# A change to a kernel

A Trainium2 kernel in Tile. Each change is traced through the code before it is run; then its result is given, and at the end why.

## The inputs

From the reference program:

~~~python
D_MODEL = 1024
BATCH = 1
SEQ = 1024
DEPTH = 2
GRID_W = 64
CTX_LEN = 256
N_MIXERS = 2
EPS = 1e-6
CHUNK = 128
A_WIDTH = 2 * D_MODEL
A_GROUPS = 8
A_GROUP_DIM = A_WIDTH // A_GROUPS
HEAD_DIM = 64
N_HEADS = D_MODEL // HEAD_DIM
N_KV_HEADS = 4
Q_PER_KV = N_HEADS // N_KV_HEADS
WINDOW = 128
BLOCK = 128
ROPE_THETA = 10000.0
N_FREQ = HEAD_DIM // 4
QKV_DIM = (N_HEADS + 2 * N_KV_HEADS) * HEAD_DIM
FFN_DIM = 2816
CONV_W = 3
N_LAYERS_A = (DEPTH + 1) // 2
N_LAYERS_B = DEPTH // 2
kernel_name = "hybrid_gmlp_swa_convglu_dit"
_drawn_inputs = setup_inputs
def setup_inputs(seed: int = 0) -> dict:
    key = jax.random.key(seed)
    ks = jax.random.split(key, 24)
    n = lambda k, shape: jax.random.normal(k, shape, jnp.float32)
    D, E, F = D_MODEL, A_WIDTH, FFN_DIM
    return {
        "x": n(ks[0], (BATCH, SEQ, D)),
        "c": n(ks[1], (BATCH, D)),
        "ctx": n(ks[2], (BATCH, CTX_LEN, D)),
        "c_ctx": n(ks[3], (D,)),
        "ada_w": n(ks[4], (DEPTH, D, 6 * D)) * (0.5 * D ** -0.5),
        "ada_b": n(ks[5], (DEPTH, 6 * D)) * 0.01,
        "norm_g": 1.0 + 0.05 * n(ks[6], (DEPTH, 4, D)),
        "a_w_in": n(ks[7], (N_LAYERS_A, D, 2 * E)) * D ** -0.5,
        "a_ln_g": 1.0 + 0.05 * n(ks[8], (N_LAYERS_A, E)),
        "a_ln_b": 0.02 * n(ks[9], (N_LAYERS_A, E)),
        "a_w_s": n(ks[10], (N_LAYERS_A, A_GROUPS, CHUNK, CHUNK)) * CHUNK ** -0.5,
        "a_b_s": 1.0 + 0.05 * n(ks[11], (N_LAYERS_A, A_GROUPS, CHUNK)),
        "a_w_out": n(ks[12], (N_LAYERS_A, E, D)) * E ** -0.5,
        "b_w_qkv": n(ks[13], (N_LAYERS_B, D, QKV_DIM)) * D ** -0.5,
        "b_b_qkv": 0.02 * n(ks[14], (N_LAYERS_B, QKV_DIM)),
        "b_sink": n(ks[15], (N_LAYERS_B, N_HEADS)),
        "b_w_o": n(ks[16], (N_LAYERS_B, N_HEADS * HEAD_DIM, D)) * (N_HEADS * HEAD_DIM) ** -0.5,
        "f_w_up": n(ks[17], (DEPTH, D, 2 * F)) * D ** -0.5,
        "f_conv_w": n(ks[18], (DEPTH, CONV_W, F)) * CONV_W ** -0.5,
        "f_conv_b": 0.02 * n(ks[19], (DEPTH, F)),
        "f_w_down": n(ks[20], (DEPTH, F, D)) * F ** -0.5,
    }
def setup_inputs(seed=0):
    import zlib
    import numpy as np
    out = dict(_drawn_inputs(seed))
    spreads = {}
    factors = {'a_ln_g': 5.141, 'a_ln_b': 8.0, 'a_b_s': 5.321, 'b_sink': 8.0, 'f_conv_b': 7.998}
    for name, (base, spread) in spreads.items():
        noise = np.random.default_rng([zlib.crc32(name.encode()), seed]).standard_normal(out[name].shape)
        drawn = base * np.exp(spread * noise) if base else spread * noise
        out[name] = __import__('jax').numpy.asarray(drawn.astype(out[name].dtype))
    for name, factor in factors.items():
        out[name] = (out[name] * factor).astype(out[name].dtype)
    return out
~~~

## The kernel

This version passes the check below. Parts that the changes do not touch are left out, as marked.

~~~python
from contextlib import ExitStack
import numpy as np
import concourse.bass as bass
import concourse.tile as tile
from concourse import mybir
from concourse.masks import make_identity
from concourse._compat import with_exitstack
F32 = mybir.dt.float32
F32R = mybir.dt.float32r
AF = mybir.ActivationFunctionType
ALU = mybir.AluOpType
P = 128
D = 1024
KD = D // P
SEQ = 1024
CTX = 256
E = 2048
FFN = 2816
NF = FFN // P
EPS = 1e-6
# ... lines 21 to 31 left out
):
# ... lines 33 to 45 left out
    V, S, G, T = Engine(nc.vector, "V"), Engine(nc.scalar, "S"), Engine(nc.gpsimd, "G"), Engine(nc.tensor, "T")
    Q = Engine(nc.sync, "Q")
    const = ctx.enter_context(tc.tile_pool(name="const", bufs=1))
    sb = ctx.enter_context(tc.tile_pool(name="sb", bufs=1))
    stage_pool = {}
    def open_pool(name):
        if stage_pool:
            stage_pool.pop("guard").__exit__(None, None, None)
        stage_pool["guard"] = tc.tile_pool(name=name, bufs=1, reuse_waits="tile")
        stage_pool["pool"] = stage_pool["guard"].__enter__()
    open_pool("mix")
    ps = ctx.enter_context(tc.tile_pool(name="ps", bufs=1, space=bass.MemoryType.PSUM))
    dr = ctx.enter_context(tc.tile_pool(name="dr", bufs=1, space=bass.MemoryType.DRAM))
    uid = [0]
    def nm(s):
        uid[0] += 1
        return f"{s}_{uid[0]}"
    def t_raw():
        return sb.tile([P, 1024], F32, name=nm("raw"), tag="raw", bufs=3)
    def t_row(dt=F32, shape=(P, 1024)):
        return sb.tile(list(shape), dt, name=nm("row"), tag="row", bufs=10)
    def t_tmp(shape=(P, 648), dt=F32):
        return stage_pool["pool"].tile(list(shape), dt, name=nm("tmp"), tag="tmp", bufs=8)
    def t_big(shape, dt=F32R):
        return stage_pool["pool"].tile(list(shape), dt, name=nm("big"), tag="big", bufs=8)
    def t_act(shape=(P, 2, 644), dt=F32R):
        return stage_pool["pool"].tile(list(shape), dt, name=nm("act"), tag="act", bufs=6)
    def t_y(shape=(P, 5, 1024), dt=F32):
# ... lines 74 to 76 left out
    def t_gate():
        return sb.tile([P, 1024], F32, name=nm("gate"), tag="gate", bufs=2)
    def t_sm(w=2):
        return sb.tile([P, w], F32, name=nm("sm"), tag="sm", bufs=24)
    def t_w(tag, dt=F32R, shape=(P, 1024)):
        return sb.tile(list(shape), dt, name=nm(tag), tag=tag, bufs=4)
    def psA(shape=(P, 2, 512)):
        return ps.tile(list(shape), F32, name=nm("psA"), tag="psA", bufs=2)
    def psB(shape=(P, 512)):
        return ps.tile(list(shape), F32, name=nm("psB"), tag="psB", bufs=4)
    def wsplit(dview, a):
        raw = t_raw()
        Q.dma_start(raw.rearrange("p (a b) -> p a b", a=a), dview)
        hi, lo = t_w("wh"), t_w("wl")
# ... lines 91 to 97 left out
    def mm3(p, wh, wl, xh, xl, first, last):
        T.matmul(p, wh, xh, start=first, stop=False)
        T.matmul(p, wh, xl, start=False, stop=False)
        T.matmul(p, wl, xh, start=False, stop=last)
    vec = lambda v: v.rearrange("(k p) -> k p", p=P)
    def load_rows(dviews):
        R = sum(v.shape[0] for v in dviews)
# ... lines 105 to 110 left out
    def cols_of(rows, R, name, wide=False):
        p = psA((P, P)) if wide else psB((P, P))
        T.transpose(out=p[:, :R], in_=rows[:R, :], identity=ident[:R, :R])
        cols = const.tile([P, R], F32, name=name)
        V.tensor_copy(cols, p[:, :R])
        return cols
    ident = const.tile([P, P], F32, name="ident")
    make_identity(nc, ident)
    ones_r = const.tile([P, P], F32R, name="ones")
# ... lines 120 to 122 left out
    ones = ones_r.bitcast(F32)
    mhalf = const.tile([P, 1], F32, name="mhalf")
# ... lines 125 to 133 left out
    def mod_cols(l, m, s):
        if (l, m) not in slots:
            slots[(l, m)] = len(slots)
        return modc[:, slots[(l, m)], s, :]
    def finish_cols(l, m, s, p, ks):
        dst = mod_cols(l, m, s)[:, ks]
        V.tensor_tensor(out=dst, in0=p, in1=abcols[:, 48 * l + 8 * m:48 * l + 8 * m + 8][:, ks], op=ALU.add)
        if m in (1, 4):
# ... lines 142 to 149 stand in the diff
            for s, acc in zip(streams, accs):
                cc = ccols[:, 8 * s + k:8 * s + k + 1]
                if k == 0:
                    V.tensor_scalar(out=acc, in0=raw, scalar1=cc, scalar2=None, op0=ALU.mult)
# ... lines 154 to 195 stand in the diff
            yield from g
    def step(gen, n=1):
        for _ in range(n):
            next(gen, None)
    xs = [None] + [dr.tile([10 * P, D], F32, name=f"xs{i}") for i in range(1, 4)]
    xT = [dr.tile([P, KD, 10 * P], F32, name=f"xT{i}") for i in range(4)]
    vscr = [dr.tile([5 * P, E], F32, name=f"vscr{i}") for i in range(2)]
# ... lines 203 to 209 stand in the diff
            return x_in[0, t * P:(t + 1) * P, :] if t < 8 else ctx_in[0, (t - 8) * P:(t - 7) * P, :]
        return xs[stage][t * P:(t + 1) * P, :]
    nrst = [0]
    def rstd_of(src, spare=None):
        if spare is None:
            junk = t_tmp((P, 1024), mybir.dt.bfloat16)
        else:
            junk = spare.bitcast(mybir.dt.bfloat16)[:, 0:1024]
        r = rstT[:, nrst[0]:nrst[0] + 1]
        nrst[0] += 1
        ss = t_sm(1)
        S.activation(junk, src, AF.Square, accum_out=ss)
        G.tensor_scalar(out=ss, in0=ss, scalar1=1.0 / D, scalar2=EPS, op0=ALU.mult, op1=ALU.add)
        G.tensor_tensor(out=r, in0=ss, in1=mhalf, op=ALU.pow)
        return r
    def normed(src, dst, spare=None):
        r = rstd_of(src, spare)
        G.tensor_scalar(out=dst, in0=src, scalar1=r, scalar2=0.0, op0=ALU.mult, op1=ALU.add)
    def flip(stage, t, xn, wide=False, mod=None):
        xt = t_row(shape=(P, KD, P))
        pw = psA((P, KD, P)) if wide else None
        pq = [pw[:, 4 * q:4 * q + 4, :] if wide else psB((P, 4, P)) for q in range(2)]
# ... lines 232 to 238 stand in the diff
        S.dma_start(xT[stage][:, :, t * P:(t + 1) * P], xt)
        return xt
    def hk(hb, z, k):
        if (z, k // 2) not in hb:
            hb[z, k // 2] = t_big((P, 2, 648))
        return hb[z, k // 2][:, k % 2, :]
    def build(hb, stage, l, mi, segs, zeros, W):
# ... lines 246 to 267 left out
    def halo(hb, xt, l, mi, c, col):
        tm = t_sm(KD)
        V.tensor_tensor(out=tm, in0=xt[:, :, c], in1=mod_cols(l, mi + 1, 0), op=ALU.mult)
        V.tensor_tensor(out=tm, in0=tm, in1=mod_cols(l, mi, 0), op=ALU.add)
        for q in range(KD // 2):
            V.tensor_copy(hb[0, q][:, :, col], tm[:, 2 * q:2 * q + 2])
            V.tensor_sub(hb[1, q][:, :, col], tm[:, 2 * q:2 * q + 2], hb[0, q][:, :, col])
    def up_cols(p, w, hb, c0, hw, halves=(0, 1)):
        wh, wl = w
        for k in range(KD):
            for i, (a, z) in enumerate(((wh, 0), (wh, 1), (wl, 0))):
                b = hk(hb, z, k)
                for h in halves:
                    T.matmul(p[:, h, :hw], a[:, k, :], b[:, c0 + h * hw:c0 + (h + 1) * hw],
                             start=(k == 0 and i == 0), stop=(k == KD - 1 and i == 2))
    def wo_steps():
# ... lines 284 to 290 stand in the diff
                eng.dma_start(woscr[:, k, :, z, :].rearrange("h p n -> p h n"),
                              w.bitcast(F32).rearrange("p (h n) -> p h n", h=2))
            yield
    active, mode = [], {"wide": False}
    def tick():
        for gen in list(active):
            if next(gen, 1):
                active.remove(gen)
    def flushes(wide=False):
        while active:
            mode["wide"] = wide
            tick()
            mode["wide"] = False
            yield
    def gated(p, gate, y, part, junk):
        ss = t_sm(1)
        S.activation(junk, p, AF.Square, accum_out=ss)
        V.tensor_tensor(out=y, in0=p, in1=gate, op=ALU.mult)
        G.tensor_scalar(out=ss, in0=ss, scalar1=1.0 / D, scalar2=part, op0=ALU.mult, op1=ALU.add)
        return ss
    def late_norm(stage, t, banks, gate, mod, on_flip):
        xr = t_row()
        Q.dma_start(xr, src_row(stage, t))
        y = t_row()
        ss = EPS
        for h in range(2):
            hs = slice(h * 512, (h + 1) * 512)
            ss = gated(banks[h], gate[:, hs], y[:, hs], ss, y.bitcast(mybir.dt.bfloat16)[:, 1024 * h:1024 * h + 512])
        yield 0
        r = t_sm(1)
        G.tensor_tensor(out=r, in0=ss, in1=mhalf, op=ALU.pow)
        V.scalar_tensor_tensor(out=xr, in0=y, scalar=r, in1=xr, op0=ALU.mult, op1=ALU.add)
        yield 0
        normed(xr, y, y)
        S.dma_start(xs[stage + 1][t * P:(t + 1) * P, :], xr)
        yield 0
        xt = flip(stage + 1, t, y, mode["wide"], mod)
        on_flip(t, xt)
# ... lines 329 to 335 stand in the diff
            tc.keep_in_program_order(scaled)
        V.tensor_tensor(out=xr, in0=xr, in1=y, op=ALU.add)
        yield 0
        normed(xr, y, y if spare else None)
        S.dma_start(xs[stage + 1][t * P:(t + 1) * P, :], xr)
        yield 0
        yield 0
        xt = flip(stage + 1, t, y, mode["wide"], mod)
        if on_flip:
            on_flip(t, xt)
    def lazy_y():
        box = []
        def y():
            if not box:
                box.append(t_y())
            return box[0]
        return y
    def down_group(w, f0, nf, acts, joff, y, first, order, last=None, build=iter(()), mids=()):
# ... lines 354 to 359 left out
        part = {}
# ... lines 361 to 386 left out
        else:
            for i in lead:
                mms(0, i, range(lead[i]))
        for h in range(2):
            for n, i in enumerate(order):
                one(h, i, lead.get(i, 0) if h == 0 else 0)
# ... lines 393 to 405 stand in the diff
    LAT, MIX = [0, 1, 2, 3, 4], [5, 6, 7, 8, 9]
    hb0 = {}
    xn0 = t_y()
    pins.update("VSTQ")
    pA0 = psA()
    pl0 = [psB() for _ in range(4)] + [pA0[:, 0, :]]
# ... lines 412 to 441 left out
        def finish(self):
            k0, nk = self.k0, self.nk
            p = pts[k0][:, 1, 256:256 + 2 * nk]
            for s in (1, 0):
                finish_cols(0, s, 0, p[:, s * nk:(s + 1) * nk], slice(k0, k0 + nk))
# ... lines 447 to 453 left out
        hi, lo = t_w("wh"), t_w("wl")
# ... lines 455 to 458 left out
        raw, hi, lo = raws.pop((nb, u))
# ... lines 460 to 467 left out
        gg, sh = mod_cols(0, 1, 0)[:, k:k + 1], mod_cols(0, 0, 0)[:, k:k + 1]
# ... lines 469 to 475 left out
        wh, wl = w0[0, k // 2]
# ... lines 477 to 482 left out
        T.transpose(out=p, in_=rows[:R, :], identity=ident[:R, :R])
# ... lines 484 to 498 left out
        V.tensor_scalar(out=xn0[:, i, :], in0=xn0[:, i, :], scalar1=r, scalar2=None, op0=ALU.mult)
# ... lines 500 to 591 left out
    cols = {}
# ... lines 593 to 604 left out
    def prep_ws():
        wt = t_row()
        Q.dma_start(wt.rearrange("p (g q) -> p g q", g=8), w_s[0].rearrange("g p q -> p g q"))
        bb = t_row()
# ... lines 609 to 615 left out
        for q in range(2):
            wq = wst[:, 512 * q:512 * q + 512].rearrange("p (g q) -> p g q", g=4)
            S.copy(wsc[q][:, :, 0, :], wq)
            V.tensor_sub(wsc[q][:, :, 1, :], wq, wsc[q][:, :, 0, :])
        yield
        p = psA((P, 8, P))
        for q in range(2):
            T.matmul(p[:, 4 * q:4 * q + 4, :], ones, wst[:, 512 * q:512 * q + 512], start=True, stop=True)
        for f in range(16):
            V.scalar_tensor_tensor(out=Bs[f // 8][:, f % 8, :], in0=p[:, f // 2, :],
# ... lines 626 to 633 stand in the diff
        else:
            nxt = w_rows(w_in[0], 0, E)
        for nb in range(4):
            if nb or not head:
                pA = psA()
                pl = [psB() for _ in range(4)] + [pA[:, 0, :]]
            for u in range(4 if nb or not head else 0):
                wh, wl = nxt
                if u < 3:
                    nxt = w_rows(w_in[0], (u + 1) * 256, E + nb * 512)
                elif nb < 3:
                    nxt = w_rows(w_in[0], 0, E + (nb + 1) * 512)
                else:
                    nxt = w_cols(w_in[0], 0)
                for k in range(2):
                    kk = 2 * u + k
                    for i in range(5):
                        hs = slice(i * P, (i + 1) * P)
# ... lines 652 to 664 left out
        G.tensor_scalar(out=rs, in0=mv[:, :, 1], scalar1=EPS, scalar2=None, op0=ALU.add)
        G.tensor_tensor(out=rs, in0=rs, in1=mhalf.to_broadcast([P, 5]), op=ALU.pow)
        V.scalar_tensor_tensor(out=nmr, in0=mv[:, :, 0], scalar=-1.0, in1=rs, op0=ALU.mult, op1=ALU.mult)
# ... lines 668 to 689 left out
        def s_part(f, wide=False):
# ... lines 691 to 721 left out
        def group(g, last=None, build=iter(()), mids=()):
            f0, n = groups[g]
            down_group(w_out[0], f0, n, [acts[m] for m in range(f0 // 2, (f0 + n) // 2)], joff, y, g == 0, order,
                       last, build, mids)
# ... lines 726 to 730 left out
        for f in range(16):
            if f + 2 < 16:
                u_part(f + 2)
            if f in (3, 7, 11):
                group((f - 3) // 4)
            if f < 14:
                s_part(f)
            if f + 2 < 16:
# ... lines 739 to 745 stand in the diff
        bw = nb // nbh
        halves = tuple(range(nbh))
        order = list(range(len(tiles)))
        y = lazy_y()
        groups = [4, 4, 4, 4, 6]
        pend = []
        f = 0
        cw = cols["cw", l]
# ... lines 754 to 778 left out
        for gi, gn in enumerate(groups):
            acts, f0 = [], f
            for fi in range(gn):
                ab(f, fi, acts)
                f += 1
                step(extra, n_extra)
                if fi == 0 and pend:
                    pend.pop()()
            if gi < len(groups) - 1:
                pend.append(lambda f0=f0, gn=gn, acts=acts, gi=gi:
# ... lines 789 to 808 stand in the diff
            S.copy(dst[0], src)
            V.tensor_sub(dst[1], src, dst[0])
        A21 = [t_row(F32R, (P, 2, 2, 256)) for c in range(2)] if n0 else None
        def combine(g):
            for c in range(2):
                tt = [t_row(shape=(P, 2, 512)) for _ in range(2)]
                for q in range(2):
                    Q.dma_start(tt[q], xT[stage][:, 4 * q + 2 * c:4 * q + 2 * c + 2, g * 512:(g + 1) * 512])
                yield
                (a11, a21), (a12, a22) = [(t[:, :, 0:256], t[:, :, 256:512]) for t in tt]
                uw = [t_row(shape=(P, 2, 2, 256)) for _ in range(2)]
                s1, s2, s3, s4 = [t[:, i] for t in uw for i in range(2)]
# ... lines 821 to 826 stand in the diff
                    split_into([A21[c][:, z] for z in range(2)], a21)
                put("a22", a22)
                yield
                G.tensor_tensor(out=s1, in0=a21, in1=a22, op=ALU.add)
                V.tensor_tensor(out=s2, in0=s1, in1=a11, op=ALU.subtract)
                put("s2", s2)
                G.tensor_tensor(out=s3, in0=a11, in1=a21, op=ALU.subtract)
# ... lines 834 to 842 stand in the diff
                    both = xt[:, 4 * q + 2 * c:4 * q + 2 * c + 2, 0:1].to_broadcast([P, 2, 2])
                    V.tensor_copy(HL[n, c][0][:, :, 0:2], both)
                    V.tensor_sub(HL[n, c][1][:, :, 0:2], both, HL[n, c][0][:, :, 0:2])
        def weights(f, out, plain):
            wa, wb = t_raw(), t_raw()
            for w, col in ((wa, f * P), (wb, FFN + f * P)):
                Q.dma_start(w.rearrange("p (a b) -> p a b", a=KD),
                            w_up[l][:, col:col + P].rearrange("(k p) n -> p k n", p=P))
            def pair(*parts):
                hi, lo = t_w("wh"), t_w("wl")
# ... lines 853 to 882 left out
        ahead = {}
        def conv_gate(f, a, N, b, where):
            c = t_row()[:, 0:N]
            S.activation(c, a[:, 1:1 + N], AF.Identity, bias=cb[:, f:f + 1], scale=cw[:, NF + f:NF + f + 1])
            V.scalar_tensor_tensor(out=c, in0=a[:, 0:N], scalar=cw[:, f:f + 1], in1=c, op0=ALU.mult, op1=ALU.add)
            V.scalar_tensor_tensor(out=c, in0=a[:, 2:2 + N], scalar=cw[:, 2 * NF + f:2 * NF + f + 1], in1=c,
                                   op0=ALU.mult, op1=ALU.add)
            S.activation(c, c, AF.Gelu_apprx_tanh)
            cv = c.rearrange("p (h n) -> p h n", n=256) if len(b.shape) == 3 else c
            V.tensor_tensor(out=cv, in0=cv, in1=b, op=ALU.mult)
            Q.dma_start(actd[f, :, where:where + N], c)
        def next_weights(nxt):
            W = ahead.pop("W")
# ... lines 896 to 902 stand in the diff
            Y, Y2 = pY[:, 0, :], pY[:, 1, :]
            for pair_, half in ((("b11", "b21"), X), (("b12", "b22"), Y)):
                for q in range(2):
                    for k in range(4):
                        wh, wl = (W[pair_[q]][z][:, k, :] for z in range(2))
                        c, kk = k // 2, k % 2
                        first = HL["a11" if q == 0 else "a12", c]
                        second = [A21[c][:, z] for z in range(2)] if q == 0 else [t[:, :, 0:256] for t in HL["a22", c]]
                        lead = 2 if half is X else 0
                        for out, src, lo, n in ((half[:, 0:256 + lead], first, 2 - lead, 256 + lead),
                                                ((X2 if half is X else Y2)[:, 0:256], second, 0, 256)):
                            st, sp = q == 0 and k == 0, q == 1 and k == 3
# ... lines 915 to 929 left out
        def up(f, groups, nxt):
# ... lines 931 to 943 left out
            N = 512 * ng
# ... lines 945 to 948 left out
            X, Y, Z = psB(), psB(), psB()
# ... lines 950 to 971 left out
            else:
                G.tensor_copy(a[:, 0:1], keep[:, f:f + 1])
            G.memset(a[:, 1 + N:2 + N], 0.0)
            step(more)
            product(Z, "s4", "b22", False)
            V.tensor_tensor(out=b2, in0=b2, in1=wide(s5), op=ALU.add)
            V.tensor_tensor(out=b1, in0=wide(Z[:, 0:n]), in1=b1, op=ALU.add)
            step(more)
            product(Y, "a22", "t4", False)
# ... lines 981 to 1026 stand in the diff
            banks = [pair[i // 2][:, i % 2, :] for i in range(4)] + [psB() for _ in range(4)]
            ws, hls = {}, {}
            def step_(n, i):
                (ah, al), (wh, wl) = hls[n], ws[n]
                tk = slice(i * P, (i + 1) * P)
                mm3(banks[i], ah[:, tk], al[:, tk], wh, wl, n == 0, n == NF - 1)
            def fetch(n):
                hls[n] = act_hl(ks[n])
                if n % 2 == 0:
                    raw = t_raw()
                    for j in range(2):
                        Q.dma_start(raw[:, j * 512:(j + 1) * 512],
                                    w_down[l][ks[n + j] * P:(ks[n + j] + 1) * P, h * 512:(h + 1) * 512])
                    hi, lo = t_w("wh"), t_w("wl")
                    split_into((hi, lo), raw)
                    for j in range(2):
                        ws[n + j] = hi[:, j * 512:(j + 1) * 512], lo[:, j * 512:(j + 1) * 512]
            nk = NF - NL if h == 1 else NF
            for n in range(nk):
# ... lines 1046 to 1051 stand in the diff
                for n in range(nk, NF):
# ... lines 1053 to 1069 stand in the diff
    def flip0():
        xr = {}
        for n in range(len(MIX) + 1):
            if n < len(MIX):
                xr[n] = t_row()
                Q.dma_start(xr[n], src_row(0, MIX[n]))
                normed(xr[n], xr[n])
            if n >= 1:
                flip(0, MIX[n - 1], xr[n - 1], True)
            yield
    def pre_b0():
        hold["h"] = {}
        return build(hold["h"], 0, 0, 0, [(0, 5 * P, 3 * P), (3 * P, SEQ, 256)], [], 640)
# ... lines 1083 to 1107 stand in the diff
    Q.dma_start(bqk, b_qkv[0, 0:1024].partition_broadcast(P))
    bkv = t_tmp((P, 512))
    Q.dma_start(bkv, b_qkv[0, 1024:1536].partition_broadcast(P))
    kst = [t_act((P, 5, 256), F32) for _ in range(2)]
    def rope_apply(dst, src, t, nh, scaled):
        o = 64 if scaled else 0
        Sb = rp[:, t, o + 32:o + 64].unsqueeze(1).to_broadcast([P, nh, 32])
# ... lines 1115 to 1117 left out
        G.tensor_tensor(out=w1[:, 0], in0=sv[:, :, 1, :], in1=Sb, op=ALU.mult)
        G.tensor_tensor(out=w1[:, 1], in0=sv[:, :, 0, :], in1=Sb, op=ALU.mult)
        Cc = rp[:, t, o:o + 32].unsqueeze(1).unsqueeze(1).to_broadcast([P, nh, 2, 32])
        V.tensor_tensor(out=dv, in0=sv, in1=Cc, op=ALU.mult)
        V.tensor_tensor(out=dv[:, :, 0, :], in0=dv[:, :, 0, :], in1=w1[:, 0], op=ALU.subtract)
        V.tensor_tensor(out=dv[:, :, 1, :], in0=dv[:, :, 1, :], in1=w1[:, 1], op=ALU.add)
# ... lines 1124 to 1146 left out
        V.tensor_tensor(out=w, in0=w, in1=bqk[:, blk * 512:(blk + 1) * 512], op=ALU.add)
# ... lines 1148 to 1157 left out
        for _ in range(n):
# ... lines 1159 to 1166 left out
        nxt = w_rows(w_qkv[0], 0, 2 * 512)
# ... lines 1168 to 1262 left out
    G.affine_select(out=mask, in_=mask, compare_op=ALU.is_ge, fill=BIG, base=0,
                    pattern=[[1, 384]], channel_multiplier=-1)
    G.affine_select(out=mask, in_=mask, compare_op=ALU.is_ge, fill=BIG, base=256,
                    pattern=[[-1, 384]], channel_multiplier=1)
# ... lines 1267 to 1270 left out
    V.tensor_scalar(out=nsnk, in0=snk, scalar1=-1.0, scalar2=None, op0=ALU.mult)
# ... lines 1272 to 1274 left out
        G.tensor_tensor(out=es, in0=snk[:, h0:h0 + 2], in1=mx[:, 0:2], op=ALU.add)
# ... lines 1276 to 1279 left out
        G.tensor_tensor(out=dn, in0=dn, in1=es, op=ALU.add)
        G.tensor_tensor(out=dn, in0=dn, in1=mone, op=ALU.pow)
# ... lines 1282 to 1374 left out
        ys = [t_acc() for n in range(nt)]
# ... lines 1376 to 1408 left out
    halos = []
# ... lines 1410 to 1417 left out
        for a, b, lo, n in sched:
# ... lines 1419 to 1453 left out
    def last_o():
        tiles = sorted(last_rows)
        acc = [psA() for _ in range(2)]
        for k in range(KD):
            raw = t_raw()
            Q.dma_start(raw, w_o[0, k * P:(k + 1) * P, :])
            hi, lo = t_w("wh"), t_w("wl")
            S.copy(hi, raw)
            V.tensor_sub(lo, raw, hi)
            for i, t in enumerate(tiles):
                oh, ol_ = last_rows[t]
                for h in range(2):
                    hs = slice(h * 512, (h + 1) * 512)
                    mm3(acc[h][:, i, :], oh[:, k, :], ol_[:, k, :], hi[:, hs], lo[:, hs], k == 0, k == KD - 1)
            tick()
            yield
        for i, t in enumerate(tiles):
# ... lines 1471 to 1477 stand in the diff
_OUTS = [((1, 1024, 1024), 'float32')]
def _rope_table():
    n_freq = HD // 4
    pos = np.arange(SEQ)
    inv = (np.float32(10000.0) ** (-(np.arange(n_freq, dtype=np.float32) / np.float32(n_freq)))).astype(np.float32)
    row = (pos // 64).astype(np.float32)
    col = (pos % 64).astype(np.float32)
    ang = np.concatenate([row[:, None] * inv, col[:, None] * inv], axis=-1).astype(np.float32)
# ... lines 1486 to 1488 left out
def kernel(**inputs):
# ... lines 1490 to 1498 left out
    for name in _INS + ["rope"]:
        a = data[name]
        arrays[f"in_{name}_dram"] = a
        args.append(nc.dram_tensor(f"in_{name}_dram", a.shape, _mybir.dt.from_np(a.dtype), kind="ExternalInput").ap())
    for i, (shape, dtype) in enumerate(_OUTS):
        dt = _mybir.dt.from_np(_np.dtype(dtype))
        args.append(nc.dram_tensor(f"out_{i}_dram", shape, dt, kind="ExternalOutput").ap())
# ... lines 1506 to 1510 left out
~~~

## The check

Each version is built for the chip and then run in the instruction-level simulator with its race detector on. The run must end, and the outputs must be finite and agree with the reference within bounds. A version can fail by a data race, a semaphore race, a deadlock, NaN or inf, wrong values, a read of memory that it has not written, or a refusal by the build. The simulator fills memory that was never written with NaN and refuses most reads of bytes that still belong to an earlier tile. Tile gives a tile its slot at its first write; tiles of one tag take their slots in the order in which the code first writes them, while other ready work may be reordered; a deadlock over slots is found when the kernel is built.

## Change 1, to the kernel above

~~~diff
--- before.py
+++ after.py
@@ -142,8 +142,7 @@
             o = 32 * l + (0 if m == 1 else 16)
             V.scalar_tensor_tensor(out=dst, in0=dst, scalar=1.0, in1=ngcols[:, o:o + 8][:, ks],
                                    op0=ALU.add, op1=ALU.mult)
-    def ada_steps(l, m, streams, space=None):
-        accs = [(space or t_acc)() for _ in streams]
+    def ada_sums(l, m, streams, accs):
         for k in range(KD):
             raw = t_raw()
             Q.dma_start(raw, ada_w[l, k * P:(k + 1) * P, m * D:(m + 1) * D])
@@ -154,42 +153,50 @@
                 else:
                     V.scalar_tensor_tensor(out=acc, in0=raw, scalar=cc, in1=acc, op0=ALU.mult, op1=ALU.add)
             yield
-        if m in (2, 5):
-            bb, ng = t_row(), t_row()
-            Q.dma_start(bb, ada_b[l, m * D:(m + 1) * D].partition_broadcast(P))
-            Q.dma_start(ng, norm_g[l, 1 if m == 2 else 3].partition_broadcast(P))
-            for s, acc in zip(streams, accs):
-                g = t_gate()
-                hi, lo = (t_row(F32R), t_row(F32R)) if space else (t_w("wh"), t_w("wl"))
-                S.copy(hi, acc)
-                V.tensor_sub(lo, acc, hi)
-                if space:
-                    yield
-                for h in range(2):
-                    hs = slice(h * 512, (h + 1) * 512)
-                    p = (psA if space else psB)((P, 512))
-                    T.matmul(p, ones_r, hi[:, hs], start=True, stop=False)
-                    T.matmul(p, ones_r, lo[:, hs], start=False, stop=True)
-                    V.tensor_tensor(out=g[:, hs], in0=p, in1=bb[:, hs], op=ALU.add)
-                V.tensor_tensor(out=g, in0=g, in1=ng, op=ALU.mult)
-                gates[(l, m, s)] = g
-        else:
-            for s, acc in zip(streams, accs):
-                if (l, m) == (0, 0):
-                    p = psB()
-                    for k in range(KD):
-                        T.matmul(p[:, k:k + 1], acc[:, k * P:(k + 1) * P], ones[:, 0:1], start=True, stop=True)
-                    finish_cols(l, m, s, p[:, 0:KD], slice(0, KD))
-                    continue
-                tot = t_sm(KD)
-                for q in range(2):
-                    p = psB((P, 4, P))
-                    for k in range(4):
-                        kk = 4 * q + k
-                        T.transpose(out=p[:, k, :], in_=acc[:, kk * P:(kk + 1) * P], identity=ident)
-                    V.tensor_reduce(out=tot[:, 4 * q:4 * q + 4], in_=p, op=ALU.add, axis=mybir.AxisListType.X)
-                finish_cols(l, m, s, tot, slice(0, KD))
+    def ada_gate(l, m, streams, accs, own):
+        bb, ng = t_row(), t_row()
+        Q.dma_start(bb, ada_b[l, m * D:(m + 1) * D].partition_broadcast(P))
+        Q.dma_start(ng, norm_g[l, 1 if m == 2 else 3].partition_broadcast(P))
+        for s, acc in zip(streams, accs):
+            g = acc if own else t_gate()
+            hi, lo = (t_row(F32R), t_row(F32R)) if own else (t_w("wh"), t_w("wl"))
+            S.copy(hi, acc)
+            V.tensor_sub(lo, acc, hi)
+            if own:
+                yield
+            for h in range(2):
+                hs = slice(h * 512, (h + 1) * 512)
+                p = (psA if own else psB)((P, 512))
+                T.matmul(p, ones_r, hi[:, hs], start=True, stop=False)
+                T.matmul(p, ones_r, lo[:, hs], start=False, stop=True)
+                V.tensor_tensor(out=g[:, hs], in0=p, in1=bb[:, hs], op=ALU.add)
+            V.tensor_tensor(out=g, in0=g, in1=ng, op=ALU.mult)
+            gates[(l, m, s)] = g
         yield
+    def ada_cols(l, m, streams, accs, wide=False):
+        for s, acc in zip(streams, accs):
+            if (l, m) == (0, 0):
+                p = psB()
+                for k in range(KD):
+                    T.matmul(p[:, k:k + 1], acc[:, k * P:(k + 1) * P], ones[:, 0:1], start=True, stop=True)
+                finish_cols(l, m, s, p[:, 0:KD], slice(0, KD))
+                continue
+            tot = t_sm(KD)
+            pw = psA((P, KD, P)) if wide else None
+            for q in range(2):
+                p = pw[:, 4 * q:4 * q + 4, :] if wide else psB((P, 4, P))
+                for k in range(4):
+                    kk = 4 * q + k
+                    T.transpose(out=p[:, k, :], in_=acc[:, kk * P:(kk + 1) * P], identity=ident)
+                V.tensor_reduce(out=tot[:, 4 * q:4 * q + 4], in_=p, op=ALU.add, axis=mybir.AxisListType.X)
+            finish_cols(l, m, s, tot, slice(0, KD))
+            if wide:
+                yield
+        yield
+    def ada_steps(l, m, streams, own=False):
+        accs = [(t_gate if own else t_acc)() for _ in streams]
+        yield from ada_sums(l, m, streams, accs)
+        yield from (ada_gate(l, m, streams, accs, own) if m in (2, 5) else ada_cols(l, m, streams, accs))
     gates = {}
     def chain(*gens):
         for g in gens:
@@ -203,7 +210,7 @@
     qscr = dr.tile([SEQ, 2 * D], F32, name="qscr")
     qraw = dr.tile([3, P, 512], F32, name="qraw")
     oscr = dr.tile([P, KD, 2, SEQ], F32, name="oscr")
-    actd = dr.tile([NF, P, SEQ], F32, name="actd")
+    actd = dr.tile([NF, P, SEQ + CTX], F32, name="actd")
     woscr = dr.tile([2, KD, P, 2, 512], F32, name="woscr")
     def src_row(stage, t):
         if stage == 0:
@@ -232,7 +239,7 @@
         for k in range(KD):
             T.transpose(out=pq[k // 4][:, k % 4, :], in_=xn[:, k * P:(k + 1) * P], identity=ident)
         for k in range(KD if mod else 0):
-            gg, sh = (mod_cols(mod[0], m, 0)[:, k:k + 1] for m in (mod[1] + 1, mod[1]))
+            gg, sh = (mod_cols(mod[0], m, 0 if t < 8 else 1)[:, k:k + 1] for m in (mod[1] + 1, mod[1]))
             S.activation(xt[:, k, :], pq[k // 4][:, k % 4, :], AF.Identity, bias=sh, scale=gg)
         for q in range(0 if mod else 2):
             S.copy(xt[:, 4 * q:4 * q + 4, :], pq[q])
@@ -284,7 +291,7 @@
         for k in range(KD):
             raw = t_raw()
             Q.dma_start(raw, w_o[0, k * P:(k + 1) * P, :])
-            hi, lo = t_w("wh"), t_w("wl")
+            hi, lo = t_row(F32R), t_row(F32R)
             S.copy(hi, raw)
             V.tensor_sub(lo, raw, hi)
             for z, (w, eng) in enumerate(((hi, S), (lo, G))):
@@ -329,7 +336,7 @@
     def post_norm(stage, t, y, gate, on_flip=None, spare=None, mod=None):
         xr = t_row()
         Q.dma_start(xr, src_row(stage, t))
-        r = rstd_of(y, t_row() if spare else None)
+        r = rstd_of(y)
         yield 0
         scaled = V.scalar_tensor_tensor(out=y, in0=y, scalar=r, in1=gate, op0=ALU.mult, op1=ALU.mult)
         if stage != 2:
@@ -393,13 +400,13 @@
                 step(build)
                 if last is not None:
                     last(h, i)
-    def finisher(stage, tiles, y, gate, order, on_flip=None):
+    def finisher(stage, tiles, y, gate, order, on_flip=None, mod=None):
         def last(h, i):
             t = tiles[i]
             if h == 0:
                 return
             tick()
-            pn = post_norm(stage, t, y()[:, i, :], gate(t), on_flip)
+            pn = post_norm(stage, t, y()[:, i, :], gate(t), on_flip, spare=mod is not None, mod=mod)
             next(pn)
             active.append(pn)
         return last
@@ -626,8 +633,7 @@
                                    scalar=cols["lnb"][:, f:f + 1], in1=bb[:, f // 2 * P:(f // 2 + 1) * P],
                                    op0=ALU.mult, op1=ALU.add)
         yield
-    def gmlp(si, hb, tiles, gate, extra, between, pre_last, on_flip=None, head=None):
-        order = list(range(5))
+    def gmlp(si, hb, tiles, gate, extra, between, pre_last, on_flip=None, head=None, order=(0, 1, 2, 3, 4), mod=None):
         st = const.tile([P, 5, 24], F32, name=nm("st"))
         if head:
             pl, nxt = head
@@ -739,7 +745,7 @@
                 v_load(f + 2)
             step(extra, 2 - f % 2)
         acts[7] = (t_act(), t_act())
-        group(3, finisher(0, tiles, y, gate, order, on_flip), pre_last(),
+        group(3, finisher(0, tiles, y, gate, order, on_flip, mod), pre_last(),
               (lambda: s_part(14, True), lambda: s_part(15, True)))
     def ffn(l, stage, hb, W, nb, tiles, joff, gate, extra, pre_last, n_extra=1):
         hw, nbh = W // 2, 1 if nb <= 512 else 2
@@ -789,20 +795,22 @@
                             down_group(w_down[l], f0, gn, acts, joff, y, gi == 0, order))
         down_group(w_down[l], f0, gn, acts, joff, y, False, order,
                    finisher(stage, tiles, y, gate, order), pre_last())
-    COMBOS = ("a11", "a12", "s1", "s2", "s3", "s4", "a22")
-    def lat_ffn(l, stage, n0, halos, gate, between, later):
+    COMBOS = ("a11", "a12", "s1", "s2", "s3", "a22", "s4")
+    def lat_ffn(l, stage, n0, halos, gate, between, steady, ctx=False, after=None):
+        cx = {}
         cw = cols["cw", l]
         cb = cols["cb", l]
         open_pool("up%d" % l)
         pool = stage_pool["pool"]
         off = {n: 2 if n in ("a11", "a12") else 0 for n in COMBOS}
         HL = {}
-        for n in COMBOS:
+        def combo(pool, n):
             for c in range(2):
                 HL[n, c] = [pool.tile([P, 2, 512 + off[n]], F32R, name=nm("cmb"), tag="cmb%d_%d%s%d" % (l, z, n, c),
                                       bufs=1) for z in range(2)]
+        for n in COMBOS[:6 if ctx else 7]:
+            combo(pool, n)
         keep = pool.tile([P, NF], F32, name=nm("keep"), tag="keep", bufs=1)
-        steady = later(lambda: pool.tile([P, 1024], F32, name=nm("lacc"), tag="lacc", bufs=1))
         def t_s():
             return pool.tile([P, 512], F32, name=nm("s"), tag="s", bufs=2)
         def split_into(dst, src):
@@ -821,6 +829,15 @@
                 def put(n, src):
                     o = off[n] + g * 256
                     split_into([HL[n, c][z][:, :, o:o + 256] for z in range(2)], src)
+                if ctx:
+                    lo, hi = (0, 4) if g == 0 else (0, 1)
+                    for q in range(2):
+                        for kk in range(2):
+                            k = 4 * q + 2 * c + kk
+                            v = tt[q][:, kk, lo * P:hi * P]
+                            S.activation(v, v, AF.Identity, bias=mod_cols(l, 3, 0)[:, k:k + 1],
+                                         scale=mod_cols(l, 4, 0)[:, k:k + 1])
+                    yield
                 put("a11", a11)
                 put("a12", a12)
                 if n0 and g == 0:
@@ -834,9 +851,33 @@
                 put("s1", s1)
                 yield
                 put("s3", s3)
-                V.tensor_tensor(out=s4, in0=a12, in1=s2, op=ALU.subtract)
-                put("s4", s4)
+                if not ctx:
+                    V.tensor_tensor(out=s4, in0=a12, in1=s2, op=ALU.subtract)
+                    put("s4", s4)
                 yield
+        inner = {}
+        def load_ctx():
+            inner["guard"] = tc.tile_pool(name="ctx%d" % l, bufs=1, reuse_waits="tile")
+            p = inner["guard"].__enter__()
+            for q in range(2):
+                r = t_row(shape=(P, 4, CTX))
+                Q.dma_start(r, xT[stage][:, 4 * q:4 * q + 4, SEQ:])
+                for z in range(2):
+                    cx[z, q] = p.tile([P, 4, CTX], F32R, name=nm("ctx"), tag="ctx%d%d" % (z, q), bufs=1)
+                split_into([cx[z, q] for z in range(2)], r)
+        def last_combo():
+            inner["guard"].__exit__(None, None, None)
+            inner["guard"] = tc.tile_pool(name="s4%d" % l, bufs=1, reuse_waits="tile")
+            combo(inner["guard"].__enter__(), "s4")
+            for g in range(2):
+                for c in range(2):
+                    r = t_row(shape=(P, 2, 2, 256))
+                    d, e = r[:, 0], r[:, 1]
+                    ga, gs = slice(2 + 256 * g, 258 + 256 * g), slice(256 * g, 256 * g + 256)
+                    V.tensor_sub(d, HL["a12", c][0][:, :, ga], HL["s2", c][0][:, :, gs])
+                    V.tensor_sub(e, HL["a12", c][1][:, :, ga], HL["s2", c][1][:, :, gs])
+                    V.tensor_tensor(out=d, in0=d, in1=e, op=ALU.add)
+                    split_into([HL["s4", c][z][:, :, gs] for z in range(2)], d)
         def edge(xt):
             for q, n in enumerate(("a11", "a12")):
                 for c in range(2):
@@ -896,7 +937,25 @@
             if nxt is None:
                 return W, iter(())
             ahead["W"] = {}
-            return W, weights(nxt[0], ahead["W"], nxt[1] == "plain")
+            return W, weights(nxt[0], ahead["W"], nxt[1] in ("plain", "ctx"))
+        def up_ctx(f, nxt, fill):
+            W, more = next_weights(nxt)
+            banks = [psB() for _ in range(2)]
+            for bank, names in zip(banks, (("b11", "b21"), ("b12", "b22"))):
+                for q in range(2):
+                    for k in range(4):
+                        wh, wl = (W[names[q]][z][:, k, :] for z in range(2))
+                        mm3(bank[:, 0:CTX], wh, wl, cx[0, q][:, k, :], cx[1, q][:, k, :],
+                            q == 0 and k == 0, q == 1 and k == 3)
+                if bank is banks[0]:
+                    a = t_row(shape=(P, 1028))
+                    for e in (0, 1 + CTX):
+                        G.memset(a[:, e:e + 1], 0.0)
+                    S.copy(a[:, 1:1 + CTX], bank[:, 0:CTX])
+                step(more)
+                step(fill)
+            step(more, 9)
+            conv_gate(f, a, CTX, banks[1][:, 0:CTX], SEQ)
         def up_plain(f, nxt, fill):
             W, more = next_weights(nxt)
             X, X2, pY = psB(), psB(), psA()
@@ -981,46 +1040,62 @@
             V.tensor_tensor(out=av[:, :, 1, :], in0=wide(Y[:, 0:n]), in1=wide(s1), op=ALU.add)
             step(more, 9)
             conv_gate(f, a, N, b, 512 * groups[0])
-        for _ in combine(0):
-            step(between)
-        while n0 and not halos:
-            step(between)
-        if n0:
-            edge(halos[0])
-        fill = chain(between, combine(1))
         halfs = [(f, "g1") for f in range(n0)]
-        jobs = [(f, "plain") for f in range(n0)]
+        jobs = [(f, "ctx") for f in range(NF if ctx else 0)] + [(f, "plain") for f in range(n0)]
         for n, f in enumerate(range(n0, NF)):
             jobs.append((f, "full"))
             if n % 3 == 2 and halfs:
                 jobs.append(halfs.pop(0))
-        first = weights(jobs[0][0], ahead.setdefault("W", {}), n0 > 0)
+        first = weights(jobs[0][0], ahead.setdefault("W", {}), jobs[0][1] != "full")
+        if ctx:
+            for _ in range(2):
+                G.memset(t_s()[:, 0:1], 0.0)
+            load_ctx()
+            fill = chain(between, combine(0), combine(1))
+        else:
+            for _ in combine(0):
+                step(between)
+            while not halos:
+                step(between)
+            edge(halos[0])
+            fill = chain(between, combine(1))
         for _ in first:
             pass
         for (f, how), nxt in zip(jobs, jobs[1:] + [None]):
-            if how == "plain":
-                up_plain(f, nxt, fill)
+            if how != "full" and how != "g1":
+                (up_ctx if how == "ctx" else up_plain)(f, nxt, fill)
                 continue
             if fill is not None:
                 step(fill, 100)
                 fill = None
+                if ctx:
+                    last_combo()
             up(f, [1] if how == "g1" else [0, 1], nxt)
             step(steady)
+        if ctx:
+            inner["guard"].__exit__(None, None, None)
         open_pool("down%d" % l)
         pool = stage_pool["pool"]
-        y = pool.tile([P, 8, 1024], F32, name=nm("y"), tag="y", bufs=1)
         ks = list(range(n0, NF)) + list(range(n0))
         NL = 6
+        ys, sums = {}, []
+        if ctx:
+            extra = chain(*[sums_of(pool, sums, 1, m, streams)
+                            for m, streams in ((0, (0, 1)), (1, (0, 1)), (3, (0,)), (4, (0,)))])
+        else:
+            extra = iter(())
         def act_hl(k):
             raw = t_raw()
-            Q.dma_start(raw, actd[k])
-            hl = [pool.tile([P, 1024], F32R, name=nm("a" + z), tag="a" + z, bufs=8) for z in "hl"]
+            Q.dma_start(raw, actd[k, :, 0:SEQ])
+            hl = [pool.tile([P, 1024], F32R, name=nm("a" + z), tag="a" + z, bufs=7) for z in "hl"]
             split_into(hl, raw)
             return hl
         def finish(t, h, p, part):
             hs = slice(h * 512, (h + 1) * 512)
             junk = pool.tile([P, 512], mybir.dt.bfloat16, name=nm("junk"), tag="junk", bufs=2)
-            return gated(p, gate(t)[:, hs], y[:, t, hs], part, junk)
+            if h == 0:
+                ys[t] = pool.tile([P, 1024], F32, name=nm("y"), tag="y%d" % t, bufs=1)
+            return gated(p, gate(t)[:, hs], ys[t][:, hs], part, junk)
         parts = {}
         for h in range(2):
             pair = [psA() for _ in range(2)]
@@ -1046,6 +1121,7 @@
                 fetch(n)
                 for i in range(8):
                     step_(n, i)
+                step(extra)
             for n in range(nk, NF):
                 fetch(n)
             for i in range(8):
@@ -1053,17 +1129,80 @@
                     step_(n, i)
                 if h == 0:
                     parts[i] = finish(i, 0, banks[i], EPS)
-                else:
-                    xr = t_row()
-                    Q.dma_start(xr[:, 0:1024], src_row(stage, i))
-                    ss = finish(i, 1, banks[i], parts[i])
-                    r = t_sm(1)
-                    G.tensor_tensor(out=r, in0=ss, in1=mhalf, op=ALU.pow)
-                    for q in range(2):
-                        hs = slice(q * 512, (q + 1) * 512)
-                        V.scalar_tensor_tensor(out=xr[:, hs], in0=y[:, i, hs], scalar=r, in1=xr[:, hs],
-                                               op0=ALU.mult, op1=ALU.add)
-                        Q.dma_start(out[0, i * P:(i + 1) * P, hs], xr[:, hs])
+                    continue
+                ss = finish(i, 1, banks[i], parts[i])
+                if ctx:
+                    active.append(lat_tail(stage, i, ys[i], ss))
+                    tick()
+                    continue
+                xr = t_row()
+                Q.dma_start(xr[:, 0:1024], src_row(stage, i))
+                r = t_sm(1)
+                G.tensor_tensor(out=r, in0=ss, in1=mhalf, op=ALU.pow)
+                for q in range(2):
+                    hs = slice(q * 512, (q + 1) * 512)
+                    V.scalar_tensor_tensor(out=xr[:, hs], in0=ys[i][:, hs], scalar=r, in1=xr[:, hs],
+                                           op0=ALU.mult, op1=ALU.add)
+                    Q.dma_start(out[0, i * P:(i + 1) * P, hs], xr[:, hs])
+        if ctx:
+            step(extra, 99)
+            ctx_down(l, stage, gate, chain(*[ada_cols(1, m, st, accs, True) for m, st, accs in sums]), after)
+    def sums_of(pool, sums, l, m, streams):
+        accs = [pool.tile([P, 1024], F32, name=nm("dacc"), tag="dacc%d%d" % (m, s), bufs=1) for s in streams]
+        yield from ada_sums(l, m, streams, accs)
+        sums.append((m, streams, accs))
+    def lat_tail(stage, t, y, ss):
+        xr = t_row()
+        Q.dma_start(xr, src_row(stage, t))
+        r = t_sm(1)
+        G.tensor_tensor(out=r, in0=ss, in1=mhalf, op=ALU.pow)
+        V.scalar_tensor_tensor(out=xr, in0=y, scalar=r, in1=xr, op0=ALU.mult, op1=ALU.add)
+        yield 0
+        normed(xr, y, y)
+        S.dma_start(xs[stage + 1][t * P:(t + 1) * P, :], xr)
+        yield 0
+        yield 0
+        flip(stage + 1, t, y, True)
+    def ctx_down(l, stage, gate, cols, after):
+        banks = [[psB() for h in range(2)] for i in range(2)]
+        ac, build_h = {}, None
+        for k in range(NF):
+            if k % 4 == 0:
+                n = min(4, NF - k)
+                raw = t_raw()
+                Q.dma_start(raw[:, 0:n * CTX].rearrange("p (k c) -> p k c", k=n),
+                            actd[k:k + n, :, SEQ:].rearrange("k p c -> p k c"))
+                hl = t_row(F32R), t_row(F32R)
+                S.copy(hl[0][:, 0:n * CTX], raw[:, 0:n * CTX])
+                V.tensor_sub(hl[1][:, 0:n * CTX], raw[:, 0:n * CTX], hl[0][:, 0:n * CTX])
+                ac = {k + j: [t[:, j * CTX:(j + 1) * CTX] for t in hl] for j in range(n)}
+            raw = t_raw()
+            Q.dma_start(raw, w_down[l][k * P:(k + 1) * P, :])
+            hi, lo = t_w("wh"), t_w("wl")
+            S.copy(hi, raw)
+            V.tensor_sub(lo, raw, hi)
+            for i in range(2):
+                tk = slice(i * P, (i + 1) * P)
+                for h in range(2):
+                    hs = slice(h * 512, (h + 1) * 512)
+                    mm3(banks[i][h], ac[k][0][:, tk], ac[k][1][:, tk], hi[:, hs], lo[:, hs], k == 0, k == NF - 1)
+            tick()
+            if k >= 2:
+                step(cols)
+            if build_h is not None:
+                step(build_h)
+            elif not active:
+                step(cols, 99)
+                build_h = after()
+        for i in range(2):
+            active.append(late_norm(stage, 8 + i, banks[i], gate(8 + i), None, lambda t, xt: None))
+        if build_h is None:
+            for _ in flushes(True):
+                pass
+            step(cols, 99)
+            build_h = after()
+        for _ in build_h:
+            tick()
     hold = {}
     def gate_of(l, m):
         return lambda t: gates[(l, m, 0 if t < 8 else 1)]
@@ -1083,25 +1222,14 @@
     gmlp(0, hb0, LAT, gate_of(0, 2),
          chain(ada_steps(0, 0, (1,)), ada_steps(0, 1, (1,)), ada_steps(0, 2, (0, 1))),
          chain(more_cols(), prep_ws(), flip0()), pre_b0, head=(pl0, w0_next))
-    def pre_f0a():
-        hold["h"] = {}
-        return build(hold["h"], 1, 0, 3, [(2, 0, 640)], [(0, 2), (642, 644)], 644)
-    def on5(t, xt):
-        if t == 5:
-            halo(hold["h"], xt, 0, 3, 0, 642)
     gmlp(1, hold["h"], MIX, gate_of(0, 2), chain(ada_steps(0, 3, (0, 1)), ada_steps(0, 4, (0, 1))),
-         flushes(True), pre_f0a, on5)
-    def pre_f0b():
-        hold["h2"] = {}
-        return build(hold["h2"], 1, 0, 3, [(1, 639, 385), (388, SEQ, 256)], [(0, 1), (386, 388), (644, 648)], 648)
-    ffn_a = hold["h"]
-    ffn(0, 1, ffn_a, 644, 640, LAT, [i * P for i in range(5)], gate_of(0, 5),
-        chain(flushes(), ada_steps(0, 5, (0, 1)), ada_steps(1, 0, (0, 1))), pre_f0b)
-    def pre_qa():
+         flushes(True), lambda: iter(()), None, order=(3, 4, 0, 1, 2), mod=(0, 3))
+    def mix_pool():
+        open_pool("mix2")
         hold["h"] = {}
         return build(hold["h"], 2, 1, 0, [(0, 0, 640)], [], 640)
-    ffn(0, 1, hold["h2"], 648, 644, MIX, [0, 128, 256, 386, 514], gate_of(0, 5),
-        chain(flushes(), ada_steps(1, 1, (0, 1)), ada_steps(1, 3, (0,)), ada_steps(1, 4, (0,)), wo_steps()), pre_qa, 2)
+    lat_ffn(0, 1, 0, [], gate_of(0, 5), flushes(True), chain(ada_steps(0, 5, (0, 1), True), wo_steps()),
+            True, mix_pool)
     rp = t_row(shape=(P, 8, P))
     Q.dma_start(rp, rope.rearrange("(t p) c -> p t c", p=P))
     bqk = t_row()
@@ -1471,7 +1599,7 @@
             active.append(late_norm(2, t, [acc[h][:, i, :] for h in range(2)], gates[(1, 2, 0)], (1, 3), on4))
             yield
     tick()
-    lat_ffn(1, 3, 5, halos, gate_of(1, 5), chain(last_o(), flushes(True)), lambda space: ada_steps(1, 5, (0,), space))
+    lat_ffn(1, 3, 5, halos, gate_of(1, 5), chain(last_o(), flushes(True)), ada_steps(1, 5, (0,), True))
     stage_pool["guard"].__exit__(None, None, None)
 _INS = ['x', 'c', 'ctx', 'c_ctx', 'ada_w', 'ada_b', 'norm_g', 'a_w_in', 'a_ln_g', 'a_ln_b', 'a_w_s', 'a_b_s',
         'a_w_out', 'b_w_qkv', 'b_b_qkv', 'b_sink', 'b_w_o', 'f_w_up', 'f_conv_w', 'f_conv_b', 'f_w_down']
~~~

### Trace

1. Hunks in order.
- `ada_steps` splits into `ada_sums`, `ada_gate`, `ada_cols`; with `own` the accumulators come from tag `gate` (bufs=2) and become the gates.
- `actd` widens to 1280 columns.
- `flip` picks stream 1 for t ≥ 8.
- `wo_steps` takes `hi, lo` from tag `row` (bufs=10).
- `post_norm` calls `rstd_of(y)` with no spare.
- `finisher` and `gmlp` pass `order`, `mod`, `spare`.
- `lat_ffn` gains `ctx`: `combo`, in-place modulation in `combine`, `load_ctx`, `last_combo`, `up_ctx`, new job order; pools `up0`, `ctx0`, `s40`.
- Down part: `y0`..`y7`, `ah`/`al` bufs 8→7, `dacc` tags, `lat_tail`, `ctx_down`.
- Driver: both layer-0 `ffn` calls become one `lat_ffn(0, 1, 0, [], ...)`, and `after` opens `mix2`.

2. Which pool does `rstd_of(y)` use? With no spare, `junk = t_tmp(...)` comes from the current stage pool. In `post_norm` it runs before the first `yield 0`, by `next(pn)` in the finisher, so for stage 0 it lands in `mix` before `open_pool("up0")`. The later `normed(xr, y, y if spare else None)` has `spare=True` for the second `gmlp`, so no `tmp` tag enters `up0`. Any stage-2 caller of `post_norm` is in left-out lines.

3. Does `mix` close while it is still used? `lat_ffn` begins with `open_pool("up0")`, whose `__exit__` closes `mix`. At that point `active` holds the last `post_norm` generators of the second `gmlp`. Order (3,4,0,1,2) gives tiles 8, 9, 5, 6, 7. Each `last` ticks once before appending, and a generator needs four ticks after `next(pn)` to reach `flip`. By the finisher's own ticks: tile 8 has 4, tile 9 has 3, tile 5 has 2, tile 6 has 1, tile 7 has 0. Ticks in the left-out lines of `down_group` and `mids` are not visible. The remaining generators access `y()[:, i, :]` after the pool switch. The body of `t_y` is left out, so its pool is not shown.

4. Who writes `xT[1][..., SEQ:]` before `load_ctx` reads it? Columns 1024..1151 come from `flip(1, 8)`, columns 1152..1279 from `flip(1, 9)`. `load_ctx()` is called before `between` is stepped once: `fill = chain(between, ...)` is only built after it. By step 3, tile 8 has flipped on the fourth tick. Tile 9: `next(pn)` reaches yield 1. The tick at tile 5 reaches yield 2, the tick at tile 6 runs `normed` and reaches yield 3, the tick at tile 7 reaches yield 4. `flip` follows yield 4 and needs one more tick. Is there one? After `last(1, 2)` the loop in `down_group` ends, `group(3, ...)` is the last line of `gmlp`. In `lat_ffn`, `weights(...)` is only created, and `load_ctx` holds no `tick()`.

5. Could `step(build)` supply it? `pre_last` is now `lambda: iter(())`, so it is empty. `mids` call `s_part(14/15, True)`, written into `acts[7]`, which the group's matmuls need; their call site is left out. `one(...)` is left out too, and a `tick()` there cannot be excluded; the visible ticks sit in `last`, `flushes`, `last_o`. Recount for tile 8, since the margin is one tick: appended at i=3; ticks at i=4, 0, 1, 2 give yield 2, yield 3, yield 4, then `flip`. Tile 8 is written. Tile 9, appended at i=4, gets ticks at i=0, 1, 2 only. On the printed lines `flip(1, 9)` is traced after `Q.dma_start(r, xT[stage][:, 4q:4q+4, SEQ:])`.

6. What follows? Dependencies are drawn in trace order, so the load of columns 1024..1279 precedes the store of 1152..1279 as a write-after-read edge. `xT[1]` is its own DRAM tile; no earlier line writes 1152..1279. The DMA reads unwritten DRAM for 128 context tokens. If nothing stops that read, it is NaN in `r`, then in `cx`, in `up_ctx` banks at f=0, in `actd[:, :, SEQ:]`, context keys and values of layer 1, and all outputs through attention. The order (3,4,0,1,2) is built to put both tiles first, and the count falls one tick short unless a left-out line ticks.

7. Modulation in `combine` for ctx. g=0 covers tokens 0..511 (tiles 0..3, unmodulated from the first `gmlp`): `lo, hi = (0, 4)`. g=1 covers 512..1023: tile 4 needs it, (0, 1); tiles 5..7 got `mod=(0, 3)` in `flip`. k = 4q+2c+kk matches the load slice. `mod_cols(0,3/4)` come from the `extra` chain: 18 steps plus exhaustion against 24 steps of `step(extra, 2 - f % 2)`, finished before group 3. `combine(1)` runs after `between` is drained, so tiles 5..7 are stored first. Correct.

8. Halo columns 0:2 of `a11`, `a12`: `edge` is not called for ctx. With n0=0 there are no plain jobs; `up(f, [0, 1])` decides whether those columns are read, and those lines are left out.

9. Tag `gate`, bufs=2. `ada_steps(0, 5, (0, 1), True)` starts at the first full job, after gates (0,2,·) were last read in `post_norm`. Both slots are free. `g = acc`: `hi`/`lo` are taken from `acc` before `g[:, hs]` is written. `steady` needs 8+3+8 = 19 steps against 22 full jobs, so `woscr` is complete. Gates (0,5,·) are last read in `late_norm` for tiles 8, 9, whose first part is run by ticks in `for _ in build_h`; gate (1,2,0) comes later. For layer 1, (1,5,0) takes the second slot, 10 steps of `steady` fit.

10. PSUM in `ctx_down`: four `psB` banks held over k=0..21; `lat_tail` flips and `ada_cols(..., True)` use `psA`. The h=1 `psB` banks 4..7 are freed by `finish` before. `late_norm` flips come after their banks are read. No cycle. In `up_ctx`, two `psB` per job, each with its own `start` at q=0,k=0; `fill` flips are wide.

11. `ctx_down` loads: k=0 n=4, 1024 columns; k=20 n=2, 512 columns; written by `conv_gate(..., SEQ)`. `cols` is built after `step(extra, 99)`, so `sums` is full. `after()` closes `down0` once `active` is empty and `cols` drained; `ys` and `dacc` are done by then.

12. Space in `down0`: y 32 KiB, `ah`+`al` 56 KiB, `dacc` 6×4 = 24 KiB, junk 2 KiB: 114 KiB. `up0`: six combos about 97 KiB, `s` 4 KiB, `ctx0` 16 KiB: 117 KiB, as the old seven-combo pool. `sb`: raw 12, row about 40, gate 8, w 32, acc unseen. The total cannot be closed.

13. Weighing. The printed ticks leave `flip(1, 9)` behind `load_ctx`, certain on every schedule if no left-out line ticks. The simulator fills unwritten memory with NaN, and the DMA reads it: the first fault is the unwritten read. Behind it rank the pool question of step 3 and space. A tick in `one` or `mids` would close step 5 and leave a pass. The forecast is a read of never-written `xT[1]` columns.

Verdict before the run: it reads memory that it has not written, or goes out of bounds (chance of passing: 42 in 100).

### Result

The version produced NaN or inf.

~~~text
NonfiniteError: xT1_96 has 65536 nan elements, 50%
~~~

## Trying a fix

Step 5 found it: `xT1_96` is `xT[1]`. One `load_ctx` read spans 128 × 4 × 256 = 131072 elements; 65536, or 50%, are tile 9's columns. A repair must tick once more before `load_ctx()`; stepping `between` keeps the wide flip and the tile order.

~~~diff
--- before.py
+++ after.py
@@ -1051,4 +1051,5 @@
             for _ in range(2):
                 G.memset(t_s()[:, 0:1], 0.0)
+            step(between)
             load_ctx()
             fill = chain(between, combine(0), combine(1))
~~~

One step of `flushes(True)` runs one tick, which takes tile 9 past its fourth yield into `flip(1, 9)`, so both stores precede both loads in the trace. Tiles 5, 6 and 7 stay in `between` ahead of `combine`. The added order puts one `psA` tile and one `row` tile before the loads; no cycle shows. The larger risk is a value or unwritten-read fault further on that the early stop hid. Chance of passing: 77 in 100.

The patched version passed the check.

The run confirms one tick suffices on the simulator; it was not run on a chip. The patch cures the fault: `load_ctx` is now traced after tile 9's `flip`, an order the data needs. "A repair must tick once more" is too strong: dropping one of the two adjacent `yield 0` lines in `post_norm` would also bring `flip(1, 9)` forward. The fixed count fails again if a yield is added before `flip` in `post_norm`.

## Why change 1 failed

The deciding rule comes from the code and the builder: dependencies follow the written order, so a read written first does not wait for the store. Before the change, `flushes()` stood first in the `extra` chain of the first layer-0 `ffn`, and `pre_f0b` read the context columns only in that call's last group.

A chip would be harmed too: the DMA would deliver old DRAM contents for 128 context tokens.

The trace in hindsight. The forecast had the failure and its place right, but not its class: step 13 and the verdict expected a read of unwritten memory, and the run reported NaN. Steps 4 and 5 decided it. Step 5 left open whether `one` or `mids` ticks; the 50% and the pass after a single added step agree with its count.

Step 9 is wrong on a point that does not touch the fault: `gate_of` gives tiles 8 and 9 stream 1, so `late_norm` is the last reader of gate (0,5,1) only, and gate (0,5,0) is last read in `finish`. That the ticks in `for _ in build_h` run its first part is not certain either: `step(build_h)` may already have exhausted the generator, whose yields are in left-out lines.

Step 5's list of visible ticks is too short: `tick()` also stands in the down part of `lat_ffn`, in `ctx_down` and on its own before the layer-1 `lat_ffn`. All of these are traced after the layer-0 `load_ctx`, so the count is untouched. Step 12 likens its 117 KiB to the old seven-combo pool, but that pool also held `lacc` and came to about 120 KiB.

Steps 3, 8 and 12 rested on left-out lines. The patched version passed with the pool switch, the halo columns and the pool sizes unchanged.

To carry over. When a new load reads a tile that a ticked generator stores, count the yields before the store against the ticks that occur before the load. Tile orders conflicting accesses as the code writes them, so a load traced before the store does not wait for it and reads what the memory held before; here that was memory never written.
